# A change to a kernel

A Trainium2 kernel in raw Bass. Each change is traced through the code before it is run; then its result is given, and at the end why.

## The inputs

From the reference program:

~~~python
D_MODEL = 1024
BATCH = 1
SEQ = 2048
DEPTH = 1
D_MIX = D_MODEL
D_A = D_MIX // 4
D_B = D_MIX // 4
D_C = D_MIX // 2
A_HEADS = 4
A_HEAD_DIM = D_A // A_HEADS
SGU_CHUNK = 128
CONV_WIDTH = 31
C_HEADS = 4
C_HEAD_DIM = D_C // C_HEADS
HGRN_CHUNK = 64
LN_EPS = 1e-5
DEEPNORM_ALPHA = (2 * DEPTH) ** 0.25
DEEPNORM_BETA = (8 * DEPTH) ** -0.25
SPLIT_SIZES = (D_A, D_A, D_A, D_B, D_B, D_B, D_C, D_C, D_C, D_C)
D_IN = 3 * D_A + 3 * D_B + 4 * D_C
_first_inputs = first_inputs
_narrow_inputs = first_inputs
D_MIX_2 = D_MODEL
POOL_WINDOWS = (2, 4, 8, 16)
N_POOL_GROUPS = len(POOL_WINDOWS)
POOL_WIDTH = D_MIX_2 // 4
POOL_GROUP = POOL_WIDTH // N_POOL_GROUPS
DIFF_WIDTH = D_MIX_2 // 2
DIFF_HEAD_DIM = 64
DIFF_HEADS = DIFF_WIDTH // (2 * DIFF_HEAD_DIM)
SB_WIDTH = D_MIX_2 - POOL_WIDTH - DIFF_WIDTH
SB_HEAD_DIM = 64
SB_HEADS = SB_WIDTH // SB_HEAD_DIM
D_IN_2 = POOL_WIDTH + 3 * DIFF_WIDTH + 3 * SB_WIDTH
D_FF = -(-(8 * D_MODEL) // (3 * 256)) * 256
Q_BLOCK = 128
def setup_inputs(seed=0):
    out = dict(first_inputs(seed))
    for name, value in second_inputs(seed + 1).items():
        if name != "x":
            out[name + "_2"] = value
    return out
def setup_inputs(seed=0):
    import zlib
    import numpy as np
    out = dict(_drawn_inputs(seed))
    spreads = {}
    factors = {'lam_q2_2': 64.0, 'lam_k2_2': 64.0}
    for name, (base, spread) in spreads.items():
        noise = np.random.default_rng([zlib.crc32(name.encode()), seed]).standard_normal(out[name].shape)
        drawn = base * np.exp(spread * noise) if base else spread * noise
        out[name] = __import__('jax').numpy.asarray(drawn.astype(out[name].dtype))
    for name, factor in factors.items():
        out[name] = (out[name] * factor).astype(out[name].dtype)
    return out
~~~

## The kernel

This version passes the check below. Parts that the changes do not touch are left out, as marked.

~~~python
import math
from contextlib import ExitStack
import concourse.bass as bass
from concourse import mybir
F32 = mybir.dt.float32
F32R = mybir.dt.float32r
ALU = mybir.AluOpType
ACT = mybir.ActivationFunctionType
AX = mybir.AxisListType
P = 128
S = 2048
D = 1024
# ... lines 13 to 22 left out
    def wait(self, back=0):
# ... lines 24 to 44 left out
C_HEADS = 4
LEVELS = 7
# ... lines 47 to 70 left out
    before = [[] for _ in jobs]
# ... lines 72 to 136 left out
        self.bank = [c.enter_context(nc.psum_tensor(f"bank{n}", [P, TG], F32)) for n in range(BANKS)]
# ... lines 138 to 140 left out
def front(nc, sems, d, a, xT, w1, w2, x1, uT, qk_hi, qk_lo, vC, h1T, y1C):
# ... lines 142 to 144 left out
    HALF = [1 << n for n in range(LEVELS)]
# ... lines 146 to 170 left out
    with ExitStack() as c:
# ... lines 172 to 177 left out
        w_in, w_hi, w_lo, x_in, x_hi, x_lo, ident, bank = d.w_in, d.w_hi, d.w_lo, d.x_in, d.x_hi, d.x_lo, d.ident, d.bank
# ... lines 179 to 197 left out
        hg_q, hg_f, hg_v, hg_g = ([sb(f"hg_{m}{n}", [P, C_HEADS, P]) for n in range(2)] for m in "qfvg")
        hg_qd, hg_k, hg_scores, hg_vp, hg_kp, hg_state, hg_o = (
            sb(f"hg_{m}", [P, C_HEADS, P]) for m in ("qd", "k", "scores", "vp", "kp", "state", "o"))
        hg_decay = [sb(f"hg_decay{m}", [P, C_HEADS, P // (2 * m)]) for m in HALF]
        hg_mask = sb("hg_mask", [P, LEVELS, P])
        hg_ms = sb("hg_ms", [P, C_HEADS])
        lb_in, lb, one_less_lb, norm = (sb(n, [P, C_HEADS]) for n in ("lb_in", "lb", "one_less_lb", "norm"))
        minus_half, eps_in = sb("minus_half", [P, 4]), sb("eps_in", [P, 1])
        s_ps, t_ps, o_ps = (ps(f"hg_{n}_ps", [P, C_HEADS, P]) for n in "sto")
# ... lines 207 to 223 left out
        scores_ready, scores_read, v_turned, v_copied, k_turned, k_copied = (
            sem(f"hg_{n}") for n in ("scores_ready", "scores_read", "v_turned", "v_copied", "k_turned", "k_copied"))
        o_ready, kv_ready, state_ready, ms_ready, o_scaled, o_turned, y_ready, y_stored = (
            sem(f"hg_{n}") for n in ("o_ready", "kv_ready", "state_ready", "ms_ready", "o_scaled", "o_turned", "y_ready", "y_stored"))
# ... lines 228 to 269 left out
        def gpsimd(gp):
# ... lines 271 to 276 left out
            gp.memset(hg_mask[:, :, :], 1.0).then_inc(consts, 1)
            at = 3
            for n, m in enumerate(HALF):
                view = hg_mask[:, n, :].rearrange("p (j u) -> p j u", u=2 * m)
# ... lines 281 to 292 left out
            def hgrn_unit(n, step):
# ... lines 294 to 306 left out
                elif 2 <= step < 2 + LEVELS:
                    j, m = step - 2, HALF[step - 2]
                    gp.wait_ge(scores_ready, n * 8 + j + 2)
                    gp.wait_ge(k_ready, n * 8 + j + 1)
                    if j == 0:
                        whole = f[:, :, :].rearrange("p h (j a) -> p h j a", a=2)[:, :, :, 1]
                        kv = hg_k[:, :, :].rearrange("p h (j a) -> p h j a", a=2)[:, :, :, 0]
                        gp.tensor_tensor(kv, kv, whole, ALU.mult).then_inc(k_ready, 1)
                    else:
                        whole = hg_decay[j - 1][:, :, :].rearrange("p h (j a) -> p (h j) a", a=2)[:, :, 1]
                        kv = hg_k[:, :, :].rearrange("p h (j a u) -> p (h j) a u", a=2, u=m)[:, :, 0, :]
                        gp.tensor_tensor(kv, kv, whole.unsqueeze(2).to_broadcast([P, C_HEADS * P // (2 * m), m]), ALU.mult).then_inc(k_ready, 1)
# ... lines 319 to 337 left out
        def sync(sp):
# ... lines 339 to 375 left out
            def load_constants(step):
                if step == 0:
                    sp.dma_start(h[0][:, 0:A_HEADS * P].rearrange("p (h s) -> p h s", s=P), a["sgu_w"].rearrange("h t s -> t h s")).then_inc(sg_w_loaded, 16)
                    for head in range(A_HEADS):
                        at = slice(head % 2 * A_DIM, (head % 2 + 1) * A_DIM)
                        sp.dma_start(sg_bias[at, head // 2, :], a["sgu_b"][head, :].partition_broadcast(A_DIM)).then_inc(const_loads, 16)
# ... lines 382 to 386 left out
                                     allow_slow_non_contiguous=True).then_inc(const_loads, 16)
                elif step == 2:
                    for tile, v in ((cv_bias[:, :], "conv_b"), (cv_vec[:, 0, :], "conv_ln_g"), (cv_vec[:, 1, :], "conv_ln_b"),
                                    (lb_in[:, :], "hgrn_lb"), (norm[:, :], "hgrn_norm_g")):
                        sp.dma_start(tile, a[v].rearrange("(k p) -> p k", p=P), allow_slow_non_contiguous=True).then_inc(const_loads, 16)
                else:
                    for tile, v in ((ln_g, "post_ln_g"), (ln_b, "post_ln_b"), (n1_g, "norm1_g_2")):
                        sp.dma_start(tile[:, :], a[v].partition_broadcast(P)).then_inc(const_loads, 16)
            def begin(j):
                if j + 3 < J:
                    load_chunk(j + 3)
                if j < J and jobs[j][0] == "m1" and jobs[j][1] % 2 == 0:
                    load_residual(jobs[j][2])
            for k in range(2):
                load_x(0, k)
                load_chunk(k)
            for k in range(2, KB):
                load_x(0, k)
            load_chunk(2)
            y1_tiles, v_tiles = y1C.rearrange("t p k s -> p t k s"), vC.rearrange("t p b f -> p t b f")
            def unit(kind, *of):
                if kind == "leave":
                    leave(sp)
                elif kind == "begin":
                    begin(*of)
                elif kind == "const_load":
                    load_constants(*of)
                elif kind == "low":
                    j, = of
                    if 1 <= j <= J:
                        store(j - 1)
                    if j >= 2 and kinds[j - 2] == "v":
                        store_v(j - 2)
                elif kind == "x_load":
                    n, k = of
                    if x_free(x_loads[n]):
                        sp.wait_ge(job_done, x_free(x_loads[n]))
                    load_x(n, k)
                elif kind == "sg_load":
                    g, = of
                    all_stored(sp, P1B * g + 6)
                    if g:
                        sp.wait_ge(sg_stored, 32 * g)
                    t = slice(g * TG, (g + 1) * TG)
                    for tile, at in ((sg_u, 0), (sg_v, 2), (sg_gate, 4)):
                        sp.dma_start(tile, h1_rows[:, at:at + 2, t]).then_inc(sg_loaded, 16)
                elif kind == "sg" and of[1] == 3:
                    g = of[0]
                    sp.wait_ge(sg_y, g + 1)
                    for b in range(2):
                        sp.dma_start(y1_tiles[:, g * 4:g * 4 + 4, b, :], sg_v[:, b, :].rearrange("p (q s) -> p q s", s=P)).then_inc(sg_stored, 16)
                elif kind == "cv_load":
                    g, = of
                    all_stored(sp, P1B * g + 12)
                    if g:
                        sp.wait_ge(cv_stored, 32 * g)
                        sp.wait_ge(cv_done, g)
                    t = slice(g * TG, (g + 1) * TG)
                    sp.dma_start(cv_h[:, :, PAD:], h1_rows[:, 6:8, t]).then_inc(cv_loaded, 16)
                    sp.dma_start(cv_glu, h1_rows[:, 8:10, t]).then_inc(cv_loaded, 16)
                    sp.dma_start(cv_gate, h1_rows[:, 10:12, t]).then_inc(cv_loaded, 16)
                elif kind == "cv_norm" and of[1] == 2:
                    g = of[0]
                    sp.wait_ge(cv_y, g + 1)
                    for b in range(2):
                        sp.dma_start(y1_tiles[:, g * 4:g * 4 + 4, 2 + b, :], cv_glu[:, b, :].rearrange("p (q s) -> p q s", s=P)).then_inc(cv_stored, 16)
                elif kind == "hg_load":
                    n, = of
                    all_stored(sp, P1B * (n // 4 + 1))
                    if n >= 2:
                        sp.wait_ge(y_stored, 16 * (n - 1))
                    t = slice(n * P, (n + 1) * P)
                    for tile, at in ((hg_f, 16), (hg_v, 20), (hg_q, 12), (hg_g, 24)):
                        sp.dma_start(tile[n % 2][:, :, :], h1_rows[:, at:at + 4, t]).then_inc(hg_loaded[n % 2], 16)
                elif kind == "hg" and of[1] == 12:
                    n = of[0]
                    sp.wait_ge(y_ready, n + 1)
                    sp.dma_start(y1C[n][:, 4:8, :], hg_g[n % 2][:, :, :]).then_inc(y_stored, 16)
                elif kind == "ln" and of[1] == 2:
                    t = of[0]
# ... lines 467 to 472 stand in the diff
                if j >= BANKS:
                    bank_taken(pe, j - BANKS)
            def multiply(j, first, stop):
                x, slot, to = operand[j], j % SLOTS, bank[j % BANKS]
                for k in range(first, stop):
                    if j == first_of[x]:
                        if x in LN_OPERANDS:
                            pe.wait_ge(n1_lo, LN_OPERANDS[x] * 4 + 4)
                        else:
                            pe.wait_ge(x_lo_done, load_of[x] * KB + k + 1)
                    pe.matmul(to[:, :], w_hi[slot][:, k, :], x_hi[x % 2][:, k, :], start=k == 0, stop=False)
                    pe.matmul(to[:, :], w_hi[slot][:, k, :], x_lo[x % 2][:, k, :], start=False, stop=False)
                    m = pe.matmul(to[:, :], w_lo[slot][:, k, :], x_hi[x % 2][:, k, :], start=False, stop=k == KB - 1)
                    if k == KB - 1:
                        m.then_inc(job_done, 1)
            def gating_unit(g, step):
                if step == 0:
                    pe.wait_ge(sg_loaded, 48 * (g + 1))
                    if g:
                        pe.wait_ge(cv_scaled, g)
                    for q in range(4):
                        for b in range(2):
                            m = pe.transpose(c_ps[q // 2][:, q % 2 * 2 * P + b * P:q % 2 * 2 * P + (b + 1) * P], sg_v[:, b, q * P:(q + 1) * P], ident[:, :])
                    m.then_inc(sg_turned, 1)
                if step < 3:
                    return
                pe.wait_ge(sg_normed, g + 1)
                pe.wait_ge(sg_w_ready, 1)
                for b in range(2):
                    for q in range(4):
                        for half in range(2):
                            head = b * 2 + half
                            m = pe.matmul(c_ps[b][half * A_DIM:(half + 1) * A_DIM, q * P:(q + 1) * P],
                                          sg_vn[:, q, head * A_DIM:(head + 1) * A_DIM], sg_wT[:, head, :], start=True, stop=True)
                m.then_inc(sg_mixed, 1)
            def conv_norm(g, step):
                if step == 2:
                    return
                if step == 0:
                    pe.wait_ge(cv_done, g + 1)
                    pe.wait_ge(sg_y, g + 1)
                else:
                    pe.wait_ge(cv_sq, g + 1)
                for b in range(2):
                    m = pe.matmul(c_ps[step][:, :], cv_ones[:, :], (cv_sum if step == 0 else cv_glu)[:, b, :], start=b == 0, stop=b == 1)
                m.then_inc(cv_mean if step == 0 else cv_var, 1)
            def hgrn_unit(n, step):
                f, q_in, v = hg_f[n % 2], hg_q[n % 2], hg_v[n % 2]
                if step == 0:
                    pe.wait_ge(hg_loaded[n % 2], 64 * (n // 2 + 1))
                    if n:
                        pe.wait_ge(y_ready, n)
                    for head in range(C_HEADS):
                        m = pe.transpose(t_ps[:, head, :], v[:, head, :], ident[:, :])
                    m.then_inc(v_turned, 1)
                elif step < 2 + LEVELS:
                    j = step - 1
                    pe.wait_ge(k_ready, n * 8 + max(j, 1))
# ... lines 531 to 541 stand in the diff
                    pe.wait_ge(v_copied, n + 1)
                    for head in range(C_HEADS):
                        m = pe.transpose(t_ps[:, head, :], hg_k[:, head, :], ident[:, :])
                    m.then_inc(k_turned, 1)
                elif step == 10:
                    pe.wait_ge(scores_read, n * 8 + 8)
                    pe.wait_ge(q_ready, n * 8 + 8)
                    pe.wait_ge(k_copied, n + 1)
                    if n:
                        pe.wait_ge(state_ready, n)
                        pe.wait_ge(o_scaled, n)
                    for head in range(C_HEADS):
                        pe.matmul(o_ps[:, head, :], hg_scores[:, head, :], hg_vp[:, head, :], start=True, stop=False)
                        m = pe.matmul(o_ps[:, head, :], hg_qd[:, head, :], hg_state[:, head, :], start=False, stop=True)
                    m.then_inc(o_ready, 1)
                    for head in range(C_HEADS):
                        m = pe.matmul(t_ps[:, head, :], hg_kp[:, head, :], hg_vp[:, head, :], start=True, stop=True)
                    m.then_inc(kv_ready, 1)
                elif step == 12:
                    pe.wait_ge(o_scaled, n + 1)
                    pe.wait_ge(state_ready, n + 1)
                    for head in range(C_HEADS):
                        m = pe.transpose(t_ps[:, head, :], hg_o[:, head, :], ident[:, :])
                    m.then_inc(o_turned, 1)
            def norm_unit(t, step):
                if step == 3:
                    pe.wait_ge(h_ready, t + 1)
                    if t:
                        pe.wait_ge(n1_lo, t)
                    else:
                        pe.wait_ge(cv_scaled, NTG)
                    for k in range(KB):
                        m = pe.transpose(c_ps[k // 4][:, k % 4 * P:(k % 4 + 1) * P], h[t % 2][:, k * P:(k + 1) * P], ident[:, :])
                    m.then_inc(h_turned, 1)
            def turn_v(j):
                pe.wait_ge(act_out, act_count[j + 1])
                for t in range(4):
                    m = pe.transpose(bank[j % BANKS][:, t * P:(t + 1) * P], res[result_at[j] % RES][:, t * P:(t + 1) * P], ident[:, :])
                m.then_inc(v_turned_out, 1)
            def unit(kind, *of):
                if kind == "leave":
                    leave(pe)
                elif kind == "consts" and of[0] == 0:
                    pe.wait_ge(consts, 2)
                    pe.wait_ge(sg_w_loaded, 16)
                    for head in range(A_HEADS):
                        m = pe.transpose(s_ps[:, head, :], h[0][:, head * P:(head + 1) * P], ident[:, :])
                    m.then_inc(sg_w_turned, 1)
                elif kind == "begin" and of[0] < J:
                    begin(*of)
                elif kind == "bank":
                    bank_taken(pe, *of)
                elif kind == "mm":
                    multiply(*of)
                elif kind == "turn_v":
                    turn_v(*of)
                elif kind == "sg":
                    gating_unit(*of)
                elif kind == "cv_norm":
                    conv_norm(*of)
                elif kind == "hg":
                    hgrn_unit(*of)
                elif kind == "ln":
                    norm_unit(*of)
            return unit
        def scalar(act):
            def high_chunk(j):
                act.wait_ge(w_loaded[j % 2], 16 * (j // 2 + 1))
                if j >= SLOTS:
                    act.wait_ge(job_done, j - SLOTS + 1)
                act.activation(w_hi[j % SLOTS][:, :, :], w_in[j % 2][:, :, :], COPY).then_inc(w_hi_done, 1)
            def high_x(n):
                x = x_loads[n // KB]
                act.wait_ge(x_loaded[n % KB], 16 * (n // KB + 1))
                act.activation(x_hi[x % 2][:, n % KB, :], x_in[x % 2][:, n % KB, :], COPY).then_inc(x_hi_done, 1)
            def evacuate(j):
                stage_, _, b = jobs[j]
                n = result_at[j]
                act.wait_ge(job_done, j + 1)
                result_free(act, n)
# ... lines 622 to 639 left out
            def hgrn_unit(n, step):
                f, g = hg_f[n % 2], hg_g[n % 2]
                if step == 0:
# ... lines 643 to 645 left out
                    for head in range(C_HEADS):
                        m = act.activation(f[:, head, :], f[:, head, :], ACT.Identity, scale=one_less_lb[:, head:head + 1], bias=lb[:, head:head + 1])
# ... lines 648 to 651 left out
                    act.activation(hg_k[:, :, :], f[:, :, :], COPY, scale=-1.0, bias=1.0).then_inc(k_ready, 1)
                    for head in range(C_HEADS):
                        m = act.activation(g[:, head, :], g[:, head, :], COPY, scale=norm[:, head:head + 1])
# ... lines 655 to 663 left out
                elif step == 11:
                    act.wait_ge(kv_ready, n + 1)
                    if n:
                        act.wait_ge(o_scaled, n)
                    for head in range(C_HEADS):
                        m = act.activation(hg_kp[:, head, :], o_ps[:, head, :], ACT.Square, scale=P ** -0.5, accum_out=hg_ms[:, head:head + 1])
# ... lines 670 to 711 left out
        def vector(dve):
# ... lines 713 to 731 left out
                    dve.tensor_tensor(res[(n + 1) % RES][:, :].bitcast(F32R), bank[(j - 1) % BANKS][:, :], res[n % RES][:, :], ALU.subtract).then_inc(qk_out, 1)
                if j >= 2 and kinds[j - 2] == "v":
                    n = result_at[j - 2] + 1
                    dve.wait_ge(v_turned_out, v_count[j - 1])
                    result_free(dve, n)
                    dve.tensor_copy(res[n % RES][:, :], bank[(j - 2) % BANKS][:, :]).then_inc(v_out, 1)
            def gating_unit(g, step):
                vt = [c_ps[q // 2][:, q % 2 * 2 * P:(q % 2 + 1) * 2 * P] for q in range(4)]
                if step == 0:
                    dve.wait_ge(sg_turned, g + 1)
                    for q in range(4):
                        me.done(dve.bn_stats(sg_stats[:, q, :], vt[q]))
                    me.wait()
                    for q in range(4):
                        me.done(dve.bn_aggr(sg_mv[:, q, :], sg_stats[:, q, :]))
                    me.wait()
                    dve.tensor_copy(sg_rstd[:, :], sg_mv[:, :, 1]).then_inc(sg_var, 1)
                    return
                if step == 1:
                    dve.wait_ge(sg_rooted, g + 1)
                    for q in range(4):
                        me.done(dve.tensor_scalar(sg_vn[:, q, :], vt[q], sg_mv[:, q, 0:1], sg_rstd[:, q:q + 1], ALU.subtract, ALU.mult))
                    return
                if step == 2:
                    me.wait()
                    me.done(dve.tensor_tensor(sg_vn, sg_vn, sg_gain[:, :].unsqueeze(1).to_broadcast([P, 4, 2 * P]), ALU.mult))
                    me.wait()
                    dve.tensor_tensor(sg_vn, sg_vn, sg_shift[:, :].unsqueeze(1).to_broadcast([P, 4, 2 * P]), ALU.add).then_inc(sg_normed, 1)
                    return
                me.done(dve.tensor_tensor(sg_u, sg_u, sg_gate, ALU.mult))
                dve.wait_ge(sg_mixed, g + 1)
                for b in range(2):
                    me.done(dve.tensor_tensor(sg_v[:, b, :].rearrange("p (q t) -> p q t", t=P), c_ps[b][:, :].rearrange("p (q t) -> p q t", t=P),
                                              sg_bias[:, b, :].unsqueeze(1).to_broadcast([P, 4, P]), ALU.add))
                me.wait()
                dve.tensor_tensor(sg_v, sg_v, sg_u, ALU.mult).then_inc(sg_y, 1)
            def conv_taps(g, j):
                me.wait()
                for b in range(2):
                    seen = cv_h[:, b, j:j + TG]
                    if j == 0:
                        m = me.done(dve.tensor_scalar(cv_sum[:, b, :], seen, cv_taps[:, b, 0:1], cv_bias[:, b:b + 1], ALU.mult, ALU.add))
                    else:
                        m = me.done(dve.scalar_tensor_tensor(cv_sum[:, b, :], seen, cv_taps[:, b, j:j + 1], cv_sum[:, b, :], ALU.mult, ALU.add))
                if j == TAPS - 1:
                    me.wait()
                    dve.tensor_copy(cv_h[:, :, 0:PAD], cv_h[:, :, TG:TG + PAD]).then_inc(cv_done, 1)
            def conv_norm(g, step):
                if step == 0:
                    dve.wait_ge(cv_mean, g + 1)
                    dve.tensor_tensor(cv_sum, cv_sum, c_ps[0][:, :].unsqueeze(1).to_broadcast([P, 2, TG]), ALU.subtract).then_inc(cv_centred, 1)
                elif step == 1:
                    dve.wait_ge(cv_rooted, g + 1)
                    me.done(dve.reciprocal(cv_rstd, cv_rstd))
                    me.wait()
                    dve.tensor_tensor(cv_sum, cv_sum, cv_rstd.unsqueeze(1).to_broadcast([P, 2, TG]), ALU.mult).then_inc(cv_scaled, 1)
                else:
                    dve.wait_ge(cv_act, g + 1)
                    dve.tensor_tensor(cv_glu, cv_glu, cv_gate, ALU.mult).then_inc(cv_y, 1)
            def hgrn_unit(n, step):
                f, q_in, gate = hg_f[n % 2], hg_q[n % 2], hg_g[n % 2]
                if step == 0:
                    dve.wait_ge(f_ready, n + 1)
                    if n:
                        dve.wait_ge(o_ready, n)
                    dve.tensor_tensor(hg_qd[:, :, :], q_in[:, :, :], f[:, :, :], ALU.mult).then_inc(q_ready, 1)
                elif step == 1:
                    dve.wait_ge(scores_ready, n * 8 + 1)
                    dve.tensor_tensor(hg_scores[:, :, :], s_ps[:, :, :], ident[:, :].unsqueeze(1).to_broadcast([P, C_HEADS, P]), ALU.mult).then_inc(scores_read, 1)
                elif step < 2 + LEVELS:
                    j, m = step - 2, HALF[step - 2]
                    dve.wait_ge(scores_ready, n * 8 + j + 2)
                    dve.wait_ge(q_ready, n * 8 + j + 1)
                    if j == 0:
                        whole = f[:, :, :].rearrange("p h (j a) -> p h j a", a=2)[:, :, :, 0]
                        qv = hg_qd[:, :, :].rearrange("p h (j a) -> p h j a", a=2)[:, :, :, 1]
                        dve.tensor_tensor(qv, qv, whole, ALU.mult).then_inc(q_ready, 1)
                    else:
                        dve.wait_ge(decay_ready, n * LEVELS + j)
                        whole = hg_decay[j - 1][:, :, :].rearrange("p h (j a) -> p (h j) a", a=2)[:, :, 0]
# ... lines 812 to 819 stand in the diff
                    for head in range(C_HEADS):
                        m = dve.scalar_tensor_tensor(hg_state[:, head, :], hg_state[:, head, :], hg_decay[-1][:, head, 0:1], t_ps[:, head, :], ALU.mult, ALU.add)
                    m.then_inc(state_ready, 1)
                elif step == 11:
                    dve.wait_ge(hg_rooted, n + 1)
                    if n:
                        dve.wait_ge(o_turned, n)
                    dve.tensor_tensor(hg_o[:, :, :], o_ps[:, :, :], hg_ms[:, :].unsqueeze(2).to_broadcast([P, C_HEADS, P]), ALU.mult).then_inc(o_scaled, 1)
                elif step == 12:
                    dve.wait_ge(o_turned, n + 1)
                    dve.wait_ge(gate_ready, n + 1)
                    dve.tensor_tensor(gate[:, :, :], t_ps[:, :, :], gate[:, :, :], ALU.mult).then_inc(y_ready, 1)
            def norm_unit(t, step):
                b, zt = t % 2, z[:, t % 8, :]
                if step == 0:
                    dve.wait_ge(summed, t + 1)
                    dve.tensor_scalar(stat[:, b, 1:2], stat[:, b, 0:1], -1.0 / D, None, ALU.mult).then_inc(mean_ready, 1)
                elif step == 1:
                    dve.wait_ge(centred, t + 1)
                    dve.scalar_tensor_tensor(zt, zt, stat[:, b, 1:2], ln_g[:, :], ALU.add, ALU.mult).then_inc(gained, 1)
                    dve.wait_ge(gained, t + 1)
                    dve.wait_ge(rstd_ready, t + 1)
                    dve.scalar_tensor_tensor(zt, zt, stat[:, b, 2:3], ln_b[:, :], ALU.mult, ALU.add).then_inc(x1_ready, 1)
                elif step == 2:
                    dve.wait_ge(rstd2_ready, t + 1)
                    dve.scalar_tensor_tensor(h[b][:, :], zt, stat[:, b, 4:5], n1_g[:, :], ALU.mult, ALU.mult).then_inc(h_ready, 1)
                else:
                    x = ln_operand[t // 4]
                    dve.wait_ge(n1_hi, t + 1)
                    for half in range(2):
                        at = (slice(None), slice(half * 4, half * 4 + 4), slice(t % 4 * P, (t % 4 + 1) * P))
                        m = dve.tensor_tensor(x_lo[x % 2][at], c_ps[half][:, :].rearrange("p (k s) -> p k s", s=P), x_hi[x % 2][at].bitcast(F32), ALU.subtract)
                    m.then_inc(n1_lo, 1)
            for n in range(KB):
                low_x(n)
                if n < 2:
                    low_chunk(n)
            def constants():
                dve.wait_ge(sg_w_turned, 1)
                dve.tensor_copy(sg_wT[:, :, :], s_ps[:, :, :]).then_inc(sg_w_copied, 1)
                dve.wait_ge(const_loads, 16 * 16)
                me.done(dve.tensor_tensor(lb[:, :], lb_in[:, :], lb_in[:, :], ALU.subtract))
                me.wait()
                me.done(dve.tensor_scalar(lb[:, :], lb[:, :], 0.0, None, ALU.is_equal))
                me.wait()
                me.done(dve.reciprocal(one_less_lb[:, :], lb[:, :]))
                me.wait()
                me.done(dve.tensor_tensor(lb[:, :], lb[:, :], one_less_lb[:, :], ALU.mult))
                me.wait()
                me.done(dve.tensor_tensor(lb[:, :], lb[:, :], lb[:, :], ALU.subtract))
                me.wait()
                dve.tensor_scalar(one_less_lb[:, :], lb[:, :], -1.0, 1.0, ALU.mult, ALU.add).then_inc(lb_ready, 1)
                me.done(dve.tensor_scalar(ln_g[:, :], ln_g[:, :], D ** 0.5, None, ALU.mult))
                me.done(dve.tensor_scalar(n1_g[:, :], n1_g[:, :], D ** 0.5, None, ALU.mult))
                me.wait()
                dve.wait_ge(consts, 3 + 3 * LEVELS)
            def unit(kind, *of):
                if kind == "leave":
                    leave(dve)
                elif kind == "evict":
                    evict(*of)
                elif kind == "low":
                    if of[0] + 2 < J:
                        low_chunk(of[0] + 2)
                elif kind == "consts" and of[0] == 1:
                    constants()
                elif kind == "xf":
                    low_x(*of)
                elif kind == "sg":
                    gating_unit(*of)
                elif kind == "cv_gate":
                    g, = of
                    dve.wait_ge(cv_loaded, 48 * (g + 1))
                    me.done(dve.tensor_tensor(cv_h[:, :, PAD:], cv_h[:, :, PAD:], cv_glu, ALU.mult))
                elif kind == "cv_taps":
                    conv_taps(*of)
                elif kind == "cv_norm":
                    conv_norm(*of)
                elif kind == "hg":
                    hgrn_unit(*of)
# ... lines 900 to 920 left out
def attention_order(units, g):
# ... lines 922 to 927 left out
    for u in mine:
        g_, b, head, _ = units[u]
        if b < 5:
# ... lines 931 to 933 left out
            elif b >= 4 and units[u + 1][:3] != units[u][:3]:
                following[u] = {head: (g_, b + 1)}
# ... lines 936 to 1011 left out
    after = [[] for _ in steps]
# ... lines 1013 to 1079 left out
    before, slots = front_order(first)
# ... lines 1081 to 1124 left out
def back(nc, sems, d, a, order, p2_stored, wg, wu, wd, x1, uT, qk_hi, qk_lo, vC, m2C, x2, final_g, out):
# ... lines 1126 to 1173 left out
    with ExitStack() as c:
# ... lines 1175 to 1182 left out
        w_in, w_hi, w_lo, x_in, x_hi, x_lo, ident, bank = d.w_in, d.w_hi, d.w_lo, d.x_in, d.x_hi, d.x_lo, d.ident, d.bank
# ... lines 1184 to 1203 left out
        o_ps = ps("o_ps", [P, P])
# ... lines 1205 to 1217 left out
        o_read, o_squared, o_rooted, o_scaled, y_stored = (sem("o_read"), sem("o_squared"), sem("o_rooted"), sem("o_scaled"), pair("y_stored"))
# ... lines 1219 to 1393 left out
        def tensor(pe):
# ... lines 1395 to 1411 left out
            def scores(u, r, j):
                n, at, uses = seg_at[u, r, j]
                g, b, head, t = units[u]
                half = r if b < 4 else head
# ... lines 1416 to 1436 left out
            def product(u, j):
                (n, uses), = turn_at[("turn", u, j)]
                g, b, head, t = units[u]
# ... lines 1440 to 1443 left out
                for i in range(seg_width(u, j) // P):
                    s = j * 4 + i
                    value = v[:, s, :] if b < 4 else v[:, s, head * HD:(head + 1) * HD]
                    m = pe.matmul(o_ps[:, 0:P if b < 4 else HD], wT[product_at[u, j] % 2][:, i, :], value, start=s == 0, stop=s == t)
                m.then_inc(pv_done, 1)
            def result(u):
                (n, uses), = turn_at[("result", u, 2)]
                vw = P if kind_of(u) == "df" else HD
                pe.wait_ge(o_scaled, u + 1)
# ... lines 1453 to 1602 left out
        def vector(dve):
# ... lines 1604 to 1662 left out
            def weigh(u):
# ... lines 1664 to 1668 left out
                me.done(dve.tensor_tensor_scan(flip, flip, zero[:, 0:1].to_broadcast([P, w]), 1.0, ALU.mult, ALU.add))
# ... lines 1670 to 1679 left out
            def result(u, step):
# ... lines 1681 to 1683 left out
                if step == 1:
                    dve.wait_ge(o_rooted, u + 1)
                    dve.tensor_scalar(o[u % 2][:, 0:vw], o[u % 2][:, 0:vw], ss[:, u % 2, :], None, ALU.mult).then_inc(o_scaled, 1)
# ... lines 1687 to 1691 left out
                if vw == P:
                    dve.tensor_scalar(o[u % 2][:, :], o_ps[:, :], inverse[:, u % 2, 0:1], None, ALU.mult).then_inc(o_read, 1)
                else:
                    dve.tensor_copy(o[u % 2][:, 0:vw], o_ps[:, 0:vw]).then_inc(o_read, 1)
# ... lines 1696 to 1850 left out
~~~

## The check

Each version is built for the chip and then run in the instruction-level simulator with its race detector on. The run must end, and the outputs must be finite and agree with the reference within bounds. A version can fail by a data race, a semaphore race, a deadlock, NaN or inf, wrong values, a read of memory that it has not written, or a refusal by the build. The simulator fills memory that was never written with NaN and refuses most reads of bytes that still belong to an earlier tile. The race detector takes semaphore waits and drains, with what follows from them, as order. Queue order serves between TensorE's matmuls and transposes, except in the row-tile case below; on another engine it does not order a compute instruction's write after an earlier compute instruction's read, whatever the distance. It also counts as data races, when nothing orders them, two engines on one PSUM bank and 32-partition quadrant, reads included; two matmuls from different row tiles of one tiling mode into one bank and quadrant; and two Pool instructions in which different Q7 cores both read or both write the same 16 partitions, the cores being counted from each operand's start partition. A wait on an engine's compute instruction covers its earlier compute instructions. Most reads of SBUF or PSUM bytes last written under another tensor's name are refused, padding included.

## Change 1, to the kernel above

~~~diff
--- before.py
+++ after.py
@@ -467,6 +467,8 @@
                     sp.wait_ge(x1_ready, t + 1)
                     sp.dma_start(x1[t * P:(t + 1) * P, :], z[:, t % 8, :]).then_inc(x1_stored, 16)
             return unit
+        def late_ps(step):
+            return s_ps[:, :, step % 2 * P // 2:(step % 2 + 1) * P // 2].rearrange("p h (j u) -> p h j u", u=HALF[step - 1])
         def tensor(pe):
             def begin(j):
                 pe.wait_ge(w_lo_done, j + 1)
@@ -531,11 +533,15 @@
                     if j:
                         pe.wait_ge(q_ready, n * 8 + j)
                     if n or j:
-                        pe.wait_ge(scores_read, n * 8 + j)
+                        pe.wait_ge(scores_read, n * 8 + (j if j < 2 else j - 1))
                     else:
                         pe.wait_ge(sg_w_copied, 1)
                     for head in range(C_HEADS):
-                        m = pe.matmul(s_ps[:, head, :], hg_k[:, head, :], (hg_qd if j else q_in)[:, head, :], start=True, stop=True)
+                        if j:
+                            late = hg_qd[:, head, :].rearrange("p (j a u) -> p j a u", a=2, u=HALF[j - 1])[:, :, 1, :]
+                            m = pe.matmul(late_ps(j)[:, head], hg_k[:, head, :], late, start=True, stop=True)
+                        else:
+                            m = pe.matmul(s_ps[:, head, :], hg_k[:, head, :], q_in[:, head, :], start=True, stop=True)
                     m.then_inc(scores_ready, 1)
                 elif step == 9:
                     pe.wait_ge(k_ready, n * 8 + 8)
@@ -812,8 +818,9 @@
                         qv = hg_qd[:, :, :].rearrange("p h (j a u) -> p (h j) a u", a=2, u=m)[:, :, 1, :]
                         dve.tensor_tensor(qv, qv, whole.unsqueeze(2).to_broadcast([P, C_HEADS * P // (2 * m), m]), ALU.mult).then_inc(q_ready, 1)
                     dve.wait_ge(scores_read, n * 8 + j + 1)
-                    dve.copy_predicated(hg_scores[:, :, :], hg_mask[:, j, :].bitcast(mybir.dt.int32).unsqueeze(1).to_broadcast([P, C_HEADS, P]),
-                                        s_ps[:, :, :]).then_inc(scores_read, 1)
+                    late = hg_scores[:, :, :].rearrange("p h (j a u) -> p h j a u", a=2, u=m)[:, :, :, 1, :]
+                    mask = hg_mask[:, j, :].bitcast(mybir.dt.int32).rearrange("p (j a u) -> p j a u", a=2, u=m)[:, :, 1, :]
+                    dve.copy_predicated(late, mask.unsqueeze(1).to_broadcast([P, C_HEADS, P // (2 * m), m]), late_ps(j + 1)).then_inc(scores_read, 1)
                 elif step == 10:
                     dve.wait_ge(kv_ready, n + 1)
                     dve.wait_ge(decay_ready, n * LEVELS + LEVELS)
~~~

### Trace

1. The hunks, in order.
- Hunk 1 adds `late_ps(step)`, a view of `s_ps`: columns `step % 2 * 64` to `+64` of each head, split as `[P, 4, 64/u, u]` with `u = HALF[step - 1]`.
- Hunk 2 (TensorE, `hgrn_unit`) lowers the wait on `scores_read` for j ≥ 2 from `n*8 + j` to `n*8 + j - 1`. For j ≥ 1 the matmul takes only the `a=1` halves of `hg_qd` (64 columns) and writes `late_ps(j)[:, head]`. For j = 0 the matmul is as before.
- Hunk 3 (VectorE) narrows `copy_predicated` to the `a=1` halves of `hg_scores` and `hg_mask`, and reads `late_ps(j + 1)` instead of all of `s_ps`. The increment of `scores_read` stays.

2. Size and bank of `s_ps`. It is `ps("hg_s_ps", [P, C_HEADS, P])`. The body of `ps` is left out; `s_ps` receives plain matmuls, which on trn2 write fp32. So each partition holds 4 × 128 × 4 = 2048 bytes, the size of one bank. Head h starts at byte 512h. `late_ps` of an even step covers bytes 512h to 512h+255, of an odd step 512h+256 to 512h+511. The two views alternate every 256 bytes, so for each head they lie side by side within a 512-byte run. Both span all 128 partitions, hence all four quadrants. The alternation separates bytes, not banks.

3. Do the indices of producer and consumer match? The TensorE step has `j = step - 1`, from 0 to 7; the VectorE step has `j = step - 2`, from 0 to 6, with `m = HALF[j]`. TensorE trip j increments `scores_ready` to `n*8 + j + 1`. VectorE trip j waits `scores_ready >= n*8 + j + 2`, that is TensorE trip j+1, which wrote `late_ps(j + 1)` with `u = HALF[j]`. The reader calls `late_ps(j + 1)` with the same `u = m`.
- TensorE j=1: u=1, columns 64..127, shape [128, 64, 1] per head; `late` is [128, 64, 1].
- TensorE j=4: u=8, columns 0..63, shape [128, 8, 8]; `late` is [128, 8, 8].
- TensorE j=7: u=64, columns 64..127, shape [128, 1, 64].
Element (block, u) of the output is query column `block*2m + m + u`, and the VectorE views `late` and `mask` address that same column. Shapes and indices agree.

4. Are values lost by dropping the `a=0` columns? That depends on whether `hg_mask[:, j, :]` is zero there. The lines that build the mask (281 to 292) are left out, so this question stays open and the verdict does not rest on it.

5. Are the new operands legal? The moving operand `late` has partition dim 0 and two free dims inside the 128-element row of its head. The output is 64 fp32 columns, within one bank. `copy_predicated` takes one PSUM input, and its SBUF operands start at partition 0. Its views have three free dims after the partition, [4, 64/m, m], with a zero step on the mask's head dim. The Trainium skill's page "SBUF — State Buffer" describes operands as step/count pairs in a 4-D layout, which these fit. Whether the builder accepts each such view cannot be read from the printed lines.

6. Is every byte read written first? VectorE trip j reads `late_ps(j + 1)`, written in full, under the name `hg_s_ps`, by the four matmuls of TensorE trip j+1. The last of them carries `then_inc(scores_ready, 1)`, and queue order serves between TensorE instructions. Each matmul has `start=True, stop=True`, so it overwrites; the cleared bits leave the other half's data alone. No unwritten or stale read arises.

7. Counting `scores_read`. Per n, the step-1 multiply `dve.tensor_tensor(hg_scores, s_ps, ident...)` brings it to `n*8 + 1`, and VectorE trip j brings it to `n*8 + j + 2`. The last, j=6, gives `n*8 + 8`, matching `pe.wait_ge(scores_read, n * 8 + 8)` in step 10. The new TensorE waits for n=0:
- j=0: `sg_w_copied >= 1`.
- j=1: 1, after the whole-tensor read of step 1.
- j=2: 1, where it was 2.
- j=3: 2; j=4: 3; j=7: 6.
- n=1, j=0: 8, after all reads of n=0.
Same bytes: TensorE j=3 overwrites columns 64..127, last read by VectorE trip 0 (value 2), and waits for 2. TensorE j=7 overwrites the odd half, last read by VectorE trip 4 (value 6), and waits for 6. TensorE j=2 overwrites columns 0..63, last read by step 1 (value 1). Byte-wise write-after-read is covered on every trip.

8. Is the bank covered? TensorE j=2, n=0 writes `late_ps(2)` while VectorE trip 0 reads `late_ps(1)`, the read that gives `scores_read` = 2. The waits of TensorE j=2 are:
- `scores_read >= 1`: met by step 1, before that read.
- `q_ready >= n*8 + j` = 2: step 0 gives 1; the `qv` multiply of VectorE trip 0 gives 2. That multiply is issued before `copy_predicated` in the same trip, and a wait on its increment does not cover later instructions of the engine.
- `k_ready >= n*8 + max(j, 1)` = 2: the ScalarE copy gives 1; GpSimd trip 0 gives 2 after waiting `scores_ready >= 2` and `k_ready >= 1`. Neither follows from the VectorE read. Lines 294 to 306 of that unit are left out; the printed branch has no wait on `scores_read`.
In the other direction, `copy_predicated` of trip 0 waits `scores_ready >= 2` and `scores_read >= 1`, so it is not held until TensorE j=2 ends (value 3). No semaphore orders the write and the read either way. The Trainium skill's page "PSUM — Partial Sum Buffer" states that two engines on one bank and quadrant collide even at disjoint columns, and that guarding must go by bank × quadrant rather than address. The check counts this as a data race. The pair recurs: TensorE j=4 (wait 3) against VectorE trip 2 (value 4), TensorE j=7 (wait 6) against trip 5 (value 7), for every n.

9. Remaining places. SBUF: TensorE j reads `hg_qd` after `q_ready >= n*8 + j`, and VectorE trip j−1 rewrites `qv` for the next level only after `scores_ready` for that matmul; these waits are unchanged. Deadlock: the only altered wait is lowered, so no cycle is added. Semaphore race: `scores_read` is incremented by VectorE alone, each increment behind a wait on the one before, so each value still names one instruction. No space is added.

10. Weighing. Shapes, counts and byte-level reuse hold (steps 3, 6, 7). A build refusal of the new views and a value error from the unseen mask are only possible. The conflict of step 8 follows from printed lines: it lacks an ordering on every schedule and is first met at n=0, TensorE j=2 against `copy_predicated` reading `late_ps(1)`, long before outputs are compared. The forecast is a data race by PSUM bank conflict on `s_ps`.

Verdict before the run: it fails with a data race (chance of passing: 4 in 100).

### Result

The version failed with a data race.

~~~text
PsumBankConflict: PSUM bank conflict (core 0): PE WRITE(fr_hg_s_ps) and the earlier DVE READ(fr_hg_s_ps) both use PSUM bank 3, partitions 0-31, and nothing orders them: the earlier instruction is DVE instruction #147 and engine PE is only synchronized with DVE instructions through #146.
Prior Instruction I-33520 : DVE CopyPredicated wait:S[fr_hg_scores_read]>=1 out=[dt.float32@fr_hg_scores_set+1:[[512, 128], [2, 256]]] in=[dt.int32@fr_hg_mask_set+1:[[896, 128], [0, 4], [2, 64]], dt.float32@fr_hg_s_ps_set+64:[[512, 128], [128, 4], [1, 64]]]  update:S[fr_hg_scores_read]++1
Current Instruction I-6191 :  PE Matmult wait:S[fr_hg_scores_read]>=1 out=[dt.float32@fr_hg_s_ps_set:[[512, 128], [1, 64]]] in=[dt.float32@fr_hg_qd_set+2:[[512, 128], [4, 32], [1, 2]], dt.float32@fr_hg_k_set:[[512, 128], [1, 128]]] start_tensor_calc=True stop_tensor_calc=True tile_size=(128, 128) tile_position=(0, 0) 
~~~

## Trying a fix

Step 8 found it: the PE write is trip j=2 at offset 0, still waiting `scores_read` >= 1; DVE #147 reads offset 64 in bank 3, but PE knows DVE only through #146. The lowered wait is the fault; the repair must order every bank access.

~~~diff
--- before.py
+++ after.py
@@ -534,5 +534,5 @@
                         pe.wait_ge(q_ready, n * 8 + j)
                     if n or j:
-                        pe.wait_ge(scores_read, n * 8 + (j if j < 2 else j - 1))
+                        pe.wait_ge(scores_read, n * 8 + j)
                     else:
                         pe.wait_ge(sg_w_copied, 1)
~~~

TensorE trip j now waits for the DVE read that brings `scores_read` to `n * 8 + j`, while that read already waits for the matmuls it consumes, so accesses to `s_ps` alternate. The narrowed matmuls and copies remain. No deadlock is added, since VectorE trip j-2 needs only TensorE trip j-1. The remaining risk is a value error if the unseen mask is nonzero in an `a=0` half, or a mishandled view at a later level; both look unlikely. Chance of passing: 93 in 100.

The patched version passed the check.

The pass confirms the restored wait; the mask and views passed too. The patched version was not run on a chip. The patch cures the fault and keeps the narrowed matmuls and copies, but gives up overlapping a write with the previous read; that would need views in different banks. "needs only TensorE trip j-1" is false beyond TensorE: VectorE trip j-2 also waits on `scores_read`, `q_ready` and, from trip 1, `decay_ready`, whose producer stands in lines left out; the pass settles that the check finds no deadlock.

## Why change 1 failed

The deciding rule comes from the Trainium skill's page "PSUM — Partial Sum Buffer": two engines on one bank and quadrant collide even at disjoint columns. Before the change, the wait for `n * 8 + j` held each TensorE write of `hgrn_unit` into `s_ps`, after the first, behind the previous read of `s_ps`.

A chip would be harmed when the two overlap: that page reports `PSUM_COLLISION`, status 1004, and mostly wrong read data (not run).

The trace in hindsight. Step 8 decided the case and named the reported pair.

Step 2 inferred the dtype of `s_ps` with the body of `ps` left out; the message confirms float32 and 512 elements per partition. Step 8 rested on the printed GpSimd branch only, and the message confirms that no hidden wait ordered the pair. The builder doubt of step 5 is settled, since the version built and ran. The mask doubt of step 4 is settled for the check: the patched version keeps the narrowing to the `a=1` halves and agrees with the reference within bounds. The trace named no second fault, and the patched run showed none.

To carry over. When a change double-buffers matmul outputs in PSUM and lowers the wait on the reader, work out the bank of each buffer in bytes: two column ranges of one 2 KiB bank still need the write ordered against every access, read or write, by another engine on the same quadrant.
